# A change to a kernel

A Trainium2 kernel in Tile. Each change is traced through the code before it is run; then its result is given, and at the end why.

## The inputs

From the reference program:

~~~python
D_MODEL = 1024
BATCH = 1
SEQ = 2048
DEPTH = 1
CHUNK = 64
N_HEADS_TOTAL = 16
HEAD_DIM = D_MODEL // N_HEADS_TOTAL
N_HEADS_A = 4
LEFT_CHUNKS = 8
BAND = (LEFT_CHUNKS + 1) * CHUNK
MAX_REL = 128
N_HEADS_B = 4
Q_BLOCK = 128
N_HEADS_C = 8
DECAY_LORA = D_MODEL // 16
AAA_LORA = D_MODEL // 16
GATE_LORA = D_MODEL // 8
WIDTH_A = N_HEADS_A * HEAD_DIM
WIDTH_B = N_HEADS_B * HEAD_DIM
WIDTH_C = N_HEADS_C * HEAD_DIM
MIX_WIDTH = WIDTH_A + WIDTH_B + WIDTH_C
COLS_A = 3 * WIDTH_A
COLS_B = 3 * WIDTH_B + N_HEADS_B
COLS_C = 3 * WIDTH_C + DECAY_LORA + AAA_LORA + GATE_LORA
IN_COLS = COLS_A + COLS_B + COLS_C
C_SPLITS = [int(s) for s in np.cumsum([WIDTH_C, WIDTH_C, WIDTH_C, DECAY_LORA, AAA_LORA])]
D_FF = ((8 * D_MODEL // 3 + 127) // 128) * 128
CONV_W = 3
RMS_EPS = 1e-6
LNX_EPS = 64e-5
NEG_INF = -1e30
kernel_name = "hybrid_chunked_fox_rwkv7_convglu"
_drawn_inputs = setup_inputs
def setup_inputs(seed: int = 0) -> dict:
    key = jax.random.key(seed)
    ks = iter(jax.random.split(key, 32))
    nrm = lambda shape, s: jax.random.normal(next(ks), shape, jnp.float32) * s
    L = DEPTH
    return {
        "x": jax.random.normal(next(ks), (BATCH, SEQ, D_MODEL), jnp.float32),
        "mix_norm_g": 1.0 + nrm((L, D_MODEL), 0.02),
        "w_in": nrm((L, D_MODEL, IN_COLS), D_MODEL ** -0.5),
        "q_norm_a": 1.0 + nrm((L, HEAD_DIM), 0.02),
        "k_norm_a": 1.0 + nrm((L, HEAD_DIM), 0.02),
        "rel_bias": nrm((L, N_HEADS_A, 2 * MAX_REL + 1), 0.5),
        "q_norm_b": 1.0 + nrm((L, HEAD_DIM), 0.02),
        "k_norm_b": 1.0 + nrm((L, HEAD_DIM), 0.02),
        "forget_bias": 3.0 + nrm((L, N_HEADS_B), 0.5),
        "shift_mu": jax.random.uniform(next(ks), (L, COLS_C), jnp.float32),
        "w0": -2.0 + nrm((L, WIDTH_C), 0.5),
        "w2": nrm((L, DECAY_LORA, WIDTH_C), 0.5 * DECAY_LORA ** -0.5),
        "a0": nrm((L, WIDTH_C), 0.1),
        "a2": nrm((L, AAA_LORA, WIDTH_C), AAA_LORA ** -0.5),
        "g2": nrm((L, GATE_LORA, WIDTH_C), GATE_LORA ** -0.5),
        "k_k": 0.85 + nrm((L, N_HEADS_C, HEAD_DIM), 0.05),
        "k_a": 1.0 + nrm((L, N_HEADS_C, HEAD_DIM), 0.05),
        "r_k": nrm((L, N_HEADS_C, HEAD_DIM), 0.1),
        "lnx_g": 1.0 + nrm((L, WIDTH_C), 0.02),
        "lnx_b": nrm((L, WIDTH_C), 0.02),
        "w_out": nrm((L, MIX_WIDTH, D_MODEL), MIX_WIDTH ** -0.5),
        "ffn_norm_g": 1.0 + nrm((L, D_MODEL), 0.02),
        "w_up": nrm((L, D_MODEL, 2 * D_FF), D_MODEL ** -0.5),
        "conv_w": nrm((L, CONV_W, D_FF), CONV_W ** -0.5),
        "conv_b": nrm((L, D_FF), 0.02),
        "w_down": nrm((L, D_FF, D_MODEL), D_FF ** -0.5),
    }
def setup_inputs(seed=0):
    import zlib
    import numpy as np
    out = dict(_drawn_inputs(seed))
    spreads = {}
    factors = {'mix_norm_g': 3.333,
     'q_norm_a': 8.0,
     'k_norm_a': 8.0,
     'rel_bias': 3.243,
     'q_norm_b': 8.0,
     'k_norm_b': 8.0,
     'w2': 2.832,
     'a0': 3.545,
     'k_k': 7.831,
     'lnx_g': 8.0,
     'lnx_b': 7.6,
     'ffn_norm_g': 3.843,
     'conv_b': 5.876}
    for name, (base, spread) in spreads.items():
        noise = np.random.default_rng([zlib.crc32(name.encode()), seed]).standard_normal(out[name].shape)
        drawn = base * np.exp(spread * noise) if base else spread * noise
        out[name] = __import__('jax').numpy.asarray(drawn.astype(out[name].dtype))
    for name, factor in factors.items():
        out[name] = (out[name] * factor).astype(out[name].dtype)
    return out
~~~

## The kernel

This version passes the check below. Parts that the changes do not touch are left out, as marked.

~~~python
import collections
import functools
import itertools
import math
from contextlib import ExitStack
import concourse.bass as bass
import concourse.tile as tile
from concourse import mybir
from concourse._compat import with_exitstack
F32 = mybir.dt.float32
F32R = mybir.dt.float32r
BF16 = mybir.dt.bfloat16
# ... lines 13 to 16 left out
DRAM = bass.MemoryType.DRAM
P = 128
SEQ = 2048
DM = 1024
KT = DM // P
TB = 512
V = lambda nc: nc.vector
# ... lines 24 to 35 stand in the diff
NB = SEQ // TB
DFF = 2816
NF = DFF // P
CHUNK = 64
LN_EPS = 64e-5
RMS_EPS = 1e-6
DECAY = math.exp(-0.5)
# ... lines 43 to 46 left out
for _name, _w in (
    ("mix_g", 8), ("ffn_g", 8), ("mu", 14), ("w0", 4), ("a0", 4), ("k_k", 4), ("k_a", 4),
    ("r_k", 4), ("lnx_g", 4), ("lnx_b", 4), ("qk_g", 4), ("rel0", 4), ("conv_w", 66), ("conv_b", 22),
# ... lines 50 to 56 left out
for _name, _w in (("ident", 128), ("ones", 128), ("blk", 128), ("ident2", 64), ("m12", 256)):
# ... lines 58 to 63 left out
def trunk_kernel(ctx: ExitStack, tc: tile.TileContext, xT, w_in, pp, cst, cau, rel, relr, w2, a2, g2, w_out, w_up, w_down, out, dbg=None):
    nc = tc.nc
    dbg = dbg or {}
    mm = nc.tensor.matmul
    def f(ap):
        return ap.bitcast(F32)
    nc.scalar.preload_act_table_set("natural_log_exp_and_others")
    const = ctx.enter_context(tc.tile_pool(name="const", bufs=1))
    dram = ctx.enter_context(tc.tile_pool(name="dram", bufs=1, space=DRAM))
    pps = const.tile([P, NPP], F32, name="pps")
    csts = const.tile([P, 256], F32, name="csts")
    def par(name, i=0):
        a = PP[name][0] + i
        return pps[:, a : a + 1]
    def cn(name):
        a, b = CC[name]
        return csts[:, a:b] if b <= 256 else cst1[:, a - 256 : b - 256]
    ident = cn("ident")
    eps = const.tile([P, 4], F32, name="eps")
    nc.vector.memset(eps[:, 0:1], RMS_EPS)
    nc.vector.memset(eps[:, 1:2], LN_EPS)
    nc.vector.memset(eps[:, 2:3], 1.0)
# ... lines 86 to 92 stand in the diff
    extD = dram.tile([4, P, EXT], F32, name="extD")
    exttD = dram.tile([4, P, EXTT], F32, name="exttD")
    def split(hi, lo, src, hi_eng=None, lo_eng=None):
# ... lines 96 to 106 stand in the diff
    lzp = p1.enter_context(tc.tile_pool(name="lzp", bufs=2))
    qd = p1.enter_context(tc.tile_pool(name="qd", bufs=2))
    scr = p1.enter_context(tc.tile_pool(name="scr", bufs=2, space=DRAM))
    ps_f = p1.enter_context(tc.tile_pool(name="ps_f", bufs=2, space=PSUM))
    ps_mm = p1.enter_context(tc.tile_pool(name="ps_mm", bufs=3, space=PSUM))
    ps_b = p1.enter_context(tc.tile_pool(name="ps_b", bufs=2, space=PSUM))
    ps_z = p1.enter_context(tc.tile_pool(name="ps_z", bufs=1, space=PSUM))
    def t512(name, tag, dt=F32):
        return (flp if tag == "fl" else t2k).tile([P, TB], dt, name=name, tag=tag, bufs=BUFS[tag])
    x0 = [t512("x0", "fr") for kt in range(KT)]
    for kt in range(KT):
# ... lines 118 to 124 left out
    nc.vector.tensor_scalar(omu, pps[:, mu0 : mu0 + 14], -1.0, 1.0, op0=ALU.mult, op1=ALU.add)
    nwa = c1.tile([P, 8], F32, name="nwa")
    w00 = PP["w0"][0]
    nc.vector.tensor_scalar(nwa, pps[:, w00 : w00 + 8], -1.0, None, op0=ALU.mult)
    oka = c1.tile([P, 4], F32, name="oka")
    ka0 = PP["k_a"][0]
    nc.vector.tensor_scalar(oka, pps[:, ka0 : ka0 + 4], -1.0, 1.0, op0=ALU.mult, op1=ALU.add)
# ... lines 132 to 134 left out
    for c in (0, 2):
        nc.vector.tensor_scalar(qkg[:, c : c + 1], qkg[:, c : c + 1], CHUNK**-0.5, None, op0=ALU.mult)
# ... lines 137 to 167 left out
    def load_w(src, n, lo_eng=None):
        w = src.shape[-1]
        raw = wl.tile([P, n, 1040 // n], F32, name="wraw", tag="wraw", bufs=BUFS["wraw"])
        nc.sync.dma_start(out=raw[:, :, 0:w], in_=src.rearrange("(k p) c -> p k c", p=P))
        hi, lo = (ws.tile([P, n, 1040 // n], F32R, name=m, tag=m, bufs=BUFS["wspl"]) for m in ("whi", "wlo"))
        split(hi[:, :, 0:w], lo[:, :, 0:w], raw[:, :, 0:w], None, lo_eng or LEV['w'](nc))
        return hi, lo
    def project(hT, c0):
        hi, lo = load_w(w_in[:, c0 : c0 + P], KT)
        ps = ps_mm.tile([P, TB], F32, name="mm")
        for kt in range(KT):
# ... lines 179 to 184 left out
        ps = yield from project(hT, CB + j * P)
        m = m or t512(name, "fr")
        nc.scalar.activation(m, ps, AF.Identity, scale=omu[:, j : j + 1])
# ... lines 188 to 194 left out
    def sigmoid(dst, src, bias, scale, rows=slice(0, P)):
        nc.scalar.activation(dst, src, AF.Exp, scale=scale, bias=bias)
        nc.scalar.activation(dst, dst, AF.Ln, bias=one[rows])
        nc.scalar.activation(dst, dst, AF.Exp, scale=-1.0)
    def prepare(b, xs):
        acc = t512("acc", "fl")
        def load(kt):
            if b == 0:
                return x0[kt]
            xt = xtp.tile([P, TB], F32, name="xt", bufs=BUFS["xt"])
            nc.sync.dma_start(out=xt, in_=xT[kt * P : (kt + 1) * P, b * TB : (b + 1) * TB])
            return xt
        for kt in range(KT):
# ... lines 208 to 212 left out
        ps = ps_mm.tile([P, TB], F32, name="mm")
        mm(ps, cn("ones"), acc, start=True, stop=True)
        rsb = xtp.tile([P, TB], F32, name="rsb")
        nc.scalar.activation(rsb, ps, AF.Ln, scale=1.0 / DM, bias=eps[:, 0:1])
        nc.scalar.activation(rsb, rsb, AF.Exp, scale=-0.5)
        def normed(kt):
            xt = load(kt)
# ... lines 220 to 223 left out
    def block_in(xs):
        hT = []
        for kt, xt in enumerate(xs):
            xt = xt() if callable(xt) else xt
# ... lines 228 to 239 left out
    def lora(w, lo, i, rows, pool=ps_mm, name="mm"):
        ps = pool.tile([P, TB], F32, name=name)
        mm(ps, w[rows, i * P : (i + 1) * P], lo[rows, :], start=True, stop=True)
        return ps
    def rwkv_front(b, i, hT, lo, res):
# ... lines 245 to 258 left out
        nc.scalar.activation(Ei, L, AF.Exp, scale=DECAY)
# ... lines 260 to 265 left out
        sps = ps_mm.tile([P, TB], F32, name="mm")
# ... lines 267 to 271 left out
        nc.scalar.activation(rn, rn, AF.Exp, scale=-0.5)
# ... lines 273 to 281 left out
        a4 = "p (a c t) -> p a c t"
# ... lines 283 to 293 left out
        for pp_ in range(0, 4, 2):
            for hp in range(2):
                ps = ps_f.tile([P, 2, 2, P], F32, name="rw")
                rows = slice(hp * 64, hp * 64 + 64)
                for a_ in range(2):
                    for c in range(2):
                        pr = pp_ + a_
# ... lines 301 to 331 left out
        for g in range(4):
            rows = slice(g * 32, g * 32 + 32)
# ... lines 334 to 352 left out
        bps = ps_mm.tile([P, TB], F32, name="mm")
# ... lines 354 to 360 left out
    def rwkv_back(s):
# ... lines 362 to 364 left out
        Y = Yt.rearrange("p (a h d) -> p a h d", a=4, h=2)
        halves = (0, 2)
        UVs, Rs, Y0s, Ws, QAs = {}, {}, {}, {}, {}
        for p0 in halves:
            ps = ps_b.tile([P, 2, 2, 2, 64], F32, name="rw")
            for a_ in range(2):
                pr = p0 + a_
# ... lines 372 to 407 left out
        for p0 in halves:
# ... lines 409 to 413 left out
            for c in range(2):
                rows = slice(c * 64, c * 64 + 64)
                nc.scalar.mul(UVs[p0][rows, :, :, c, :].rearrange("p a h d -> p (a h) d"), ps[rows, :, 1, :], -1.0)
        yield NEED[4]
        for p0 in halves:
            QA = QAs[p0] = t512("QA", "bk").rearrange("p (a c n) -> p a c n", a=2, c=2)
            for c in range(2):
                ps = ps_b.tile([P, 2, P], F32, name="rw")
                rows = slice(c * 64, c * 64 + 64)
# ... lines 423 to 438 left out
        for p0 in halves:
            z = ps_z.tile([P, 2, 2, 2, 64], F32, name="z")
            steps = [(a_, c) for a_ in range(2) for c in range(2)]
            for a_, c in steps:
# ... lines 443 to 446 left out
                ch = (p0 + a_) * 2 + c
# ... lines 448 to 453 left out
        st = sp.tile([P, 8], F32, name="st")
        nc.vector.tensor_reduce(st, Y8, axis=AX.X, op=ALU.add)
        nc.vector.tensor_scalar(st, st, 1.0 / 64, None, op0=ALU.mult)
        nc.vector.tensor_tensor(Y8, Y8, st.unsqueeze(2).to_broadcast([P, 8, 64]), op=ALU.subtract)
# ... lines 458 to 462 left out
        nc.scalar.activation(st2, st2, AF.Exp, scale=-0.5)
        nc.vector.tensor_tensor(Y8, Y8, st2.unsqueeze(2).to_broadcast([P, 8, 64]), op=ALU.mult)
        yield NEED[7]
        ps = ps_b.tile([P, TB], F32, name="rw")
        for pr in range(4):
            nc.tensor.transpose(ps[:, pr * P : (pr + 1) * P], Y[:, pr].rearrange("p h d -> p (h d)"), ident)
        yl = t512("yl", "bp")
        nc.scalar.activation(yl, ps, AF.Identity, scale=par("lnx_g", i), bias=par("lnx_b", i))
        bv = t512("bv", "bp")
        nc.sync.dma_start(out=bv, in_=bD)
        nc.gpsimd.tensor_tensor(yl, yl, bv, op=ALU.add)
        gps = lora(gg, lg, i, slice(0, P), ps_b, "rw")
        nc.vector.tensor_tensor(yl, yl, gps, op=ALU.mult)
        nc.gpsimd.dma_start(out=yD[512 + i * P : 512 + (i + 1) * P, b * TB : (b + 1) * TB], in_=yl)
    def qk_in(b, hT, n):
        ts_ = slice(b * TB, (b + 1) * TB)
        ps = yield from project(hT, (0, 128, 256, 384, 768, 896, 1024, 1152)[n])
        sq = t512("sq", "fl")
        nc.scalar.activation(sq, ps, AF.Square)
        yield 0
        sps = ps_mm.tile([P, TB], F32, name="mm")
        mm(sps, cn("blk"), sq, start=True, stop=True)
        rn = t512("rn", "fl")
        nc.scalar.activation(rn, sps, AF.Ln, scale=1.0 / 64, bias=eps[:, 0:1])
        nc.scalar.activation(rn, rn, AF.Exp, scale=-0.5)
        g = qkg[:, n // 2 : n // 2 + 1]
        nc.vector.scalar_tensor_tensor(rn, ps, g, rn, op0=ALU.mult, op1=ALU.mult)
        qh = t512("qh", "fl", F32R)
        ql = t512("ql", "fl", F32R)
        split(qh, ql, rn)
        nc.sync.dma_start(out=qkD[n, 0, :, ts_], in_=f(qh))
        nc.sync.dma_start(out=qkD[n, 1, :, ts_], in_=f(ql))
    def v_in(b, hT, g):
        c0, n = ((512, 256), (1280, 260))[g]
        whl = [load_w(w_in[hf * 512 : hf * 512 + 512, c0 : c0 + n], 4, nc.vector) for hf in range(2)]
        if g == 1:
            fz = t512("fz", "fl")[0:4, :]
        for tt in range(4):
            ps = ps_mm.tile([P, TB], F32, name="mm")
            tk = slice(tt * P, (tt + 1) * P)
            for kt in range(KT):
                hi, lo = (t[:, kt % 4, 0:n] for t in whl[kt // 4])
                mm(ps[:, 0:n], hT[kt][:, 0, tk], hi, start=(kt == 0), stop=False)
# ... lines 506 to 517 stand in the diff
    def forget(b, z):
        ts_ = slice(b * TB, (b + 1) * TB)
        fb = pps[0:4, PP["fb"][0] : PP["fb"][1]]
        e = t512("fe", "fl")[0:4, :]
        nc.vector.tensor_scalar(z, z, fb, None, op0=ALU.add)
        nc.scalar.activation(e, z, AF.Abs)
        nc.scalar.activation(e, e, AF.Exp, scale=-1.0)
        nc.scalar.activation(e, e, AF.Ln, bias=one[0:4])
        nc.vector.scalar_tensor_tensor(z, z, 0.0, e, op0=ALU.min, op1=ALU.subtract)
        nc.vector.memset(e, 1.0)
        cu = z
        nc.vector.tensor_tensor_scan(cu, e, z, ccar, op0=ALU.mult, op1=ALU.add)
        nc.vector.tensor_copy(out=ccar, in_=cu[:, TB - 1 : TB])
        nc.vector.tensor_scalar(cu, cu, -1.0, None, op0=ALU.mult)
        ch = t512("ch", "fl", F32R)[0:4, :]
        cl = t512("cl", "fl", F32R)[0:4, :]
        split(ch, cl, cu)
        nc.sync.dma_start(out=ckD[:, 0, ts_], in_=f(ch))
        nc.sync.dma_start(out=ckD[:, 1, ts_], in_=f(cl))
# ... lines 537 to 563 left out
    def fill(b, hT, names):
        return pipelined([v_in(b, hT, int(n[1])) if n[0] == "v" else qk_in(b, hT, int(n[1])) for n in names.split()])
    plan = ["q0 q1 v0", "q2 q3", "q4 q5 v1", "q6 q7", ""]
    last = ["", "q0", "q2", "v0", ""]
    def bias_rows():
        for n, src, dst, c0 in ((EXT, rel, extD, 512), (EXTT, relr, exttD, 0)):
            row = wl.tile([4, 1040], F32, name="row", tag="wraw", bufs=BUFS["wraw"])
            nc.sync.dma_start(out=row[:, c0 : c0 + 255], in_=src[:, 1:256])
            flat = slice(1, 512) if c0 else slice(255, EXTT)
            nc.sync.dma_start(out=row[:, n : n + 1], in_=rel[:, 0:1])
            nc.vector.tensor_copy(out=row[:, flat], in_=row[:, n : n + 1].to_broadcast([4, flat.stop - flat.start]))
            if c0:
                nc.vector.tensor_copy(out=row[:, 0:1], in_=row[:, n : n + 1])
            rowD = dram.tile([4, n], F32, name="rowD")
            nc.sync.dma_start(out=rowD, in_=row[:, 0:n])
            for h in range(4):
                nc.sync.dma_start(out=dst[h], in_=rowD[h : h + 1, :].to_broadcast([P, n]))
# ... lines 581 to 583 left out
    for b in range(NB):
        hT = block_in(xs)
        xs = []
        jobs = plan if b + 1 < NB else last
        lo = {}
        for i in range(4):
            res = {}
            weave(
                back,
                lora_in(hT, lo) if i == 0 else (),
                rwkv_front(b, i, hT, lo, res),
                prepare(b + 1, xs) if i == 2 and b + 1 < NB else (),
                fill(b, hT, jobs[i]),
            )
            back = rwkv_back(res)
            if b == 1 and i == 1:
                bias_rows()
    weave(None, fill(b, hT, "q1 q3 v1"))
# ... lines 602 to 617 stand in the diff
    idb = c2.tile([P, P], BF16, name="idb")
    nc.vector.tensor_copy(out=idb, in_=ident)
    caub = c2.tile([P, 2, P], BF16, name="caub")
    cauf = c2.tile([P, 2, P], F32, name="cauf")
    nc.sync.dma_start(out=cauf, in_=cau)
# ... lines 623 to 645 stand in the diff
        QM = qp.tile([70, TB], F32R, name=f"QM{r}")
        for q in (Q2, QM):
            nc.gpsimd.memset(f(q[64:70, :]), 1.0)
        nc.gpsimd.memset(f(QM[64:68, :]), 0.0)
        Qs.append((Q1, Q2, QM))
    def head(n, c=0, parts=1):
# ... lines 652 to 658 stand in the diff
        nc.sync.dma_start(out=f(K1[64:128, ts_]), in_=qkD[qt + 2, 1, rows, ts_])
# ... lines 660 to 680 stand in the diff
            i = qb * 4 + il
            qs = slice(il * P, (il + 1) * P)
            m = M[:, il : il + 1]
            if g == 0:
                j0 = max(0, i - 4)
                nk = (i + 1 - j0) * P
                ps = ps_s.tile([P, 1024], F32, name="s")
                junk = sm.tile([P, 640], BF16, name="sj", bufs=2)
                if nk <= 512:
                    nn = max(nk, 256)
                    mm(ps[:, 0:nn], Q1[0:64, qs], K1[0:64, j0 * P : j0 * P + nn], start=True, stop=True)
                    sv, tv, ja = ps[:, 0:nk], TS[:, h, 640 - nk : 640], junk[:, 0:nk]
                else:
                    for hf in range(2):
                        k0 = j0 * P + hf * 320
                        mm(ps[:, hf * 512 : hf * 512 + 320], Q1[0:64, qs], K1[0:64, k0 : k0 + 320], start=True, stop=True)
                    sv = ps.rearrange("p (a k) -> p a k", a=2)[:, :, 0:320]
                    tv = TS[:, h, :].rearrange("p (a k) -> p a k", a=2)
                    ja = junk.rearrange("p (a k) -> p a k", a=2)
                nc.vector.tensor_tensor_reduce(ja, sv, tv, 1.0, -3e38, op0=ALU.add, op1=ALU.max, accum_out=m)
                yield
            else:
                n_all = (i + 1) * P
                m2 = sm.tile([P, 2], F32, name="m2") if n_all > 1024 else None
                for k0 in range(0, n_all, 1024):
                    nk = min(1024, n_all - k0)
                    ps = ps_s.tile([P, 1024], F32, name="s")
                    for s0 in range(0, nk, 512):
                        n1 = min(512, nk - s0)
                        last = k0 + s0 + n1 == n_all
                        nn = max(n1, 256)
                        mm(ps[:, s0 : s0 + nn], QM[:, qs], K2[:, k0 + s0 : k0 + s0 + nn], start=True, stop=not last)
                        if last:
                            mm(ps[:, s0 + n1 - P : s0 + n1], idb, caub[:, 0, :], start=False, stop=True)
                    mo = m if m2 is None else m2[:, k0 // 1024 : k0 // 1024 + 1]
                    nc.vector.tensor_reduce(mo, ps[:, 0:nk], axis=AX.X, op=ALU.max)
                    yield
                if m2 is not None:
                    nc.vector.tensor_tensor(m, m2[:, 0:1], m2[:, 1:2], op=ALU.max)
        mp = ps_s.tile([P, 1024], F32, name="s")
        nc.tensor.transpose(mp[0:4, 0:P], M, ident)
# ... lines 722 to 736 stand in the diff
        order = [0, 1, 2, 3] + ([-1, -2, -3, -4] if g == 0 else list(range(-1, -4 * qb - 1, -1)))
        order = [jl for jl in order if 4 * qb + jl >= 0]
        for idx, jl in enumerate(order):
            j = 4 * qb + jl
            lo = max(0, jl * P)
            hi = min(TB, jl * P + 640) if g == 0 else TB
            clo, chi = (lo, hi) if hi - lo >= 256 else ((0, 256) if lo == 0 else (256, 512))
            ps = ps_t.tile([P, TB], F32, name="st")
            ks = slice(j * P, (j + 1) * P)
            diag = g == 1 and jl >= 0
            mm(ps[:, clo:chi], K1[:, ks], Q1[:, clo:chi], start=True, stop=False)
# ... lines 748 to 812 stand in the diff
                next(sh, None) if sh else None
# ... lines 814 to 829 stand in the diff
        return ps_x.tile([P, TB], F32, name="ps", tag="ps")
    rsb = [c4.tile([P, 2 * HN], F32, name=f"rsb{b}") for b in range(len(BL))]
    def build(Bs, b, src, tmp):
        n = BL[b][1]
        for j in range(4):
            h1, h2 = src(j), src(j + 4)
            for kt, h in ((j, h1), (j + 4, h2)):
                nc.vector.scalar_tensor_tensor(
                    h[:, 0 : 2 * n], h[:, 0 : 2 * n], par("ffn_g", kt), rsb[b][:, 0 : 2 * n], op0=ALU.mult, op1=ALU.mult
                )
            b11, b12, b21, b22 = h1[:, 0:n], h1[:, n : 2 * n], h2[:, 0:n], h2[:, n : 2 * n]
            t1, t2, t3, t4 = (tmp()[:, 0:n] for _ in range(4))
            nc.gpsimd.tensor_tensor(t3, b22, b12, op=ALU.subtract)
            nc.gpsimd.tensor_tensor(t2, t3, b11, op=ALU.add)
            nc.gpsimd.tensor_tensor(t1, b12, b11, op=ALU.subtract)
            nc.gpsimd.tensor_tensor(t4, t2, b21, op=ALU.subtract)
            for p, o in enumerate((b11, b21, t2, t3, t1, b22, t4)):
                split(Bs[p][:, j, 0, 0:n], Bs[p][:, j, 1, 0:n], o)
                yield
    def factors():
        return [c4.tile([P, 4, 2, HN], F32R, name=f"B{p}") for p in range(7)]
# ... lines 851 to 856 stand in the diff
            ts_ = slice(t0 + hf * n, t0 + hf * n + n)
            cs = slice(hf * n, hf * n + n)
            pss = [bank()[:, 0:n] for ct in range(KT - (todo is not None))]
# ... lines 860 to 877 stand in the diff
                    pss.append(bank()[:, 0:n])
                    for k_ in range(k + 1):
                        add(k_, KT - 1)
                    if b == 1 and hf == 0:
                        Bs = factors()
                        work = build(Bs, 0, lambda kt, done=done: done[kt], tmp3)
                for _ in itertools.islice(work, WPACE):
                    pass
            if hf == 0:
                for _ in work:
                    pass
                Y = [y3.tile([P, 2 * HN], F32, name=f"Y{ct}", bufs=1) for ct in range(KT)]
                for ct in range(KT):
                    nc.sync.dma_start(out=Y[ct][:, 0 : 2 * n], in_=xT[ct * P : (ct + 1) * P, t0 : t0 + 2 * n])
            acc = rsb[b][:, cs]
            for ct in range(KT):
                xt = Y[ct][:, cs]
                nc.vector.tensor_tensor(xt, xt, pss[ct], op=ALU.add)
                nc.sync.dma_start(out=x2D[ct * P : (ct + 1) * P, ts_], in_=xt)
                sq = tmp3()[:, 0:n] if ct else acc
                nc.scalar.activation(sq, xt, AF.Square)
                if ct:
                    (nc.vector if ts_.stop == SEQ else nc.gpsimd).tensor_tensor(acc, acc, sq, op=ALU.add)
            def stats(r=acc, n=n):
                ps = bank()[:, 0:n]
                mm(ps, cn("ones"), r, start=True, stop=True)
                nc.scalar.activation(r, ps, AF.Ln, scale=1.0 / DM, bias=eps[:, 0:1])
                nc.scalar.activation(r, r, AF.Exp, scale=-0.5)
            todo = stats
# ... lines 907 to 921 stand in the diff
    def tmp4():
        return u4.tile([P, HN], F32, name="u", tag="u")
    def up_w(fi):
        raws = []
        for part in range(2):
            raw = raw4([P, KT, P])
            nc.sync.dma_start(out=raw, in_=w_up[fi, part])
            raws.append(raw)
        (a11, a12), (a21, a22) = ((r[:, 0:4], r[:, 4:8]) for r in raws)
        s1, s2, s3, s_4 = (s4.tile([P, 4, P], F32, name="S", tag="S") for _ in range(4))
        nc.gpsimd.tensor_tensor(s1, a21, a22, op=ALU.add)
        nc.gpsimd.tensor_tensor(s2, s1, a11, op=ALU.subtract)
        nc.gpsimd.tensor_tensor(s3, a11, a21, op=ALU.subtract)
        nc.gpsimd.tensor_tensor(s_4, a12, s2, op=ALU.subtract)
        return a11, a12, s2, s3, s1, s_4, a22
    def ffn_up(Bs, left, fi, n):
        def product(p):
            whl = ws4.tile([P, 2, 4, P], F32R, name="wu")
            split(whl[:, 0], whl[:, 1], left[p])
# ... lines 941 to 946 left out
        gt = t4.tile([P, 2 + 2 * HN], F32, name="gt")
        vv = t4.tile([P, 2 * HN], F32, name="vv", bufs=BUFS["vv"])
        u, u3 = tmp4()[:, 0:n], tmp4()[:, 0:n]
        nc.gpsimd.tensor_copy(out=gt[:, 0:2], in_=gcar[:, fi, :])
        nc.scalar.copy(u, product(0))
        nc.vector.tensor_tensor(gt[:, 2 : 2 + n], u, product(1), op=ALU.add)
        p4 = product(6)
        nc.vector.tensor_tensor(u, u, product(2), op=ALU.add)
        nc.vector.tensor_tensor(u3, u, product(3), op=ALU.add)
        nc.vector.tensor_tensor(vv[:, 0:n], u3, p4, op=ALU.subtract)
        ps = product(4)
        nc.vector.tensor_tensor(u, u, ps, op=ALU.add)
        nc.vector.tensor_tensor(vv[:, n : 2 * n], u3, ps, op=ALU.add)
        nc.vector.tensor_tensor(gt[:, 2 + n : 2 + 2 * n], u, product(5), op=ALU.add)
# ... lines 961 to 968 left out
        hid = hb4.tile([P, 2, 2 * HN], F32R, name="hid")
        split(hid[:, 0, 0 : 2 * n], hid[:, 1, 0 : 2 * n], cv)
        return hid
    def down_w(fi):
        raw = raw4([P, DM])
# ... lines 974 to 977 left out
    def ffn_down(acc, grp, n):
        for ct in range(KT):
            ch = slice(ct * P, (ct + 1) * P)
            for hf in range(2):
                cs = slice(hf * n, hf * n + n)
# ... lines 983 to 990 left out
    for b, (t0, n) in enumerate(BL):
        ts_ = slice(t0, t0 + 2 * n)
        acc = [a4.tile([P, 2 * HN], F32, name=f"acc{ct}") for ct in range(KT)]
        for ct in range(KT):
            nc.sync.dma_start(out=acc[ct][:, 0 : 2 * n], in_=x2D[ct * P : (ct + 1) * P, ts_])
        ready, work = [], iter(())
        for fi in range(NF):
            left = left_ if left_ is not None else up_w(fi)
            ready.append(ffn_up(Bs, left, fi, n))
# ... lines 1000 to 1002 left out
            left_ = up_w((fi + 1) % NF) if fi + 1 < NF or b + 1 < len(BL) else None
            if G < len(ready) and fi < NF - G:
# ... lines 1005 to 1007 left out
            if fi % G == 0 and fi < NF - G:
                wds = [down_w(fi + u) for u in range(G)]
        if b + 1 < len(BL):
            t1, n1 = BL[b + 1]
            def load(kt, t1=t1, n1=n1):
                xt = x4.tile([P, 2 * HN], F32, name="x4")
                nc.sync.dma_start(out=xt[:, 0 : 2 * n1], in_=x2D[kt * P : (kt + 1) * P, t1 : t1 + 2 * n1])
                return xt
            Bs = factors()
            work = build(Bs, b + 1, load, tmp4)
        while ready:
            for _ in ffn_down(acc, list(zip(ready, wds)), n):
                for _ in itertools.islice(work, PACE):
                    pass
            ready = ready[G:]
            if ready:
                wds = [down_w(NF - G + u) for u in range(G)]
        for _ in work:
            pass
# ... lines 1027 to 1033 stand in the diff
    import numpy as np
    g = {n: np.asarray(a) for n, a in inputs.items()}
    f32 = np.float32
    def cols(a, n):
        return np.ascontiguousarray(a.reshape(n, P).T)
    pk = np.zeros((P, NPP), f32)
    def put(name, a):
# ... lines 1041 to 1044 left out
    for n, s in (("w0", "w0"), ("a0", "a0"), ("k_k", "k_k"), ("k_a", "k_a"), ("r_k", "r_k"), ("lnx_g", "lnx_g"), ("lnx_b", "lnx_b")):
        put(n, cols(g[s][0].reshape(-1), 4))
    put("qk_g", np.stack([np.concatenate([g[n][0]] * 2) for n in ("q_norm_a", "k_norm_a", "q_norm_b", "k_norm_b")], 1))
    put("rel0", np.broadcast_to(g["rel_bias"][0, :, 0], (P, 4)))
    put("conv_w", np.concatenate([cols(g["conv_w"][0, t], NF) for t in range(3)], 1))
    put("conv_b", cols(g["conv_b"][0], NF))
# ... lines 1051 to 1053 left out
    ck[:, slice(*CC["ident"])] = p_ == t_
    ck[:, slice(*CC["ones"])] = 1.0
    ck[:, slice(*CC["blk"])] = p_ // 64 == t_ // 64
    ck[:, slice(*CC["ident2"])] = p_ % 64 == t_[:, :64]
    strict, upto = np.where(p_ % 64 < t_[:, :64], f32(1), f32(0)), np.where(p_ % 64 <= t_[:, :64], f32(1), f32(0))
    ck[:, slice(*CC["m12"])] = np.concatenate(
# ... lines 1060 to 1079 left out
def kernel(**inputs):
# ... lines 1081 to 1086 left out
    for name in _INS:
        arrays[f"in_{name}_dram"] = data[name]
        args.append(nc.dram_tensor(f"in_{name}_dram", data[name].shape, F32, kind="ExternalInput").ap())
    args.append(nc.dram_tensor("out_0_dram", OUT, F32, kind="ExternalOutput").ap())
# ... lines 1091 to 1094 left out
~~~

## The check

Each version is built for the chip and then run in the instruction-level simulator with its race detector on. The run must end, and the outputs must be finite and agree with the reference within bounds. A version can fail by a data race, a semaphore race, a deadlock, NaN or inf, wrong values, a read of memory that it has not written, or a refusal by the build. The simulator fills memory that was never written with NaN and refuses most reads of bytes that still belong to an earlier tile. Tile gives a tile its slot at its first write; tiles of one tag take their slots in the order in which the code first writes them, while other ready work may be reordered; a deadlock over slots is found when the kernel is built.

## Change 1, to the kernel above

~~~diff
--- before.py
+++ after.py
@@ -24,12 +24,16 @@
 G_ = lambda nc: nc.gpsimd
 LEV = {'acc': G_, 'w': G_, 'kka': V, 'kf': V, 'rk': V, 'n': V, 'l': V}
 NEED = (8, 8, 8, 8, 8, 8, 8, 32)
-AHEAD = 3
+AHEAD = 4
 XG = 4
-BUFS = {"fr": 8, "bk": 8, "bp": 4, "fl": 5, "wraw": 3, "wspl": 2, "xt": 4, "pr": 6, "st": 4, "raw": 3, "yh": 6, "xr": 3, "tmp": 5, "wu": 3, "s4": 4, "hid": 4, "x4": 4, "vv": 1}
+BUFS = {"fr": 8, "bk": 8, "bp": 4, "fl": 5, "wraw": 3, "wspl": 2, "xt": 4, "pr": 3, "p2": 6, "vs": 1, "st": 4, "raw": 3, "yh": 5, "xr": 3, "tmp": 5, "wu": 4, "s4": 4, "hid": 4, "x4": 3, "vv": 1}
 PACE = 1
 KSTAT = 1
 WPACE = 5
+QQ = lambda nc: nc.scalar
+BQ = lambda nc: nc.scalar
+PVL = lambda nc, i: (nc.vector, nc.gpsimd)[i % 2]
+PVH = lambda nc, i: None
 BL = ((0, 344), (688, 340), (1368, 340))
 HN = 344
 OUT = (1024, 2048)
@@ -86,7 +90,8 @@
     nc.vector.memset(eps[:, 3:4], -1.0)
     one = eps[:, 2:3]
     qkD = dram.tile([8, 2, P, SEQ], F32, name="qkD")
-    vD = dram.tile([2, SEQ, 256], F32, name="vD")
+    vA = dram.tile([4, P, 16, 64], F32, name="vA")
+    vB = dram.tile([4, 2, P, 16, 64], F32, name="vB")
     ckD = dram.tile([4, 2, SEQ], F32, name="ckD")
     yD = dram.tile([DM, SEQ], F32, name="yD")
     x2D = dram.tile([DM, SEQ], F32, name="x2D")
@@ -96,11 +101,11 @@
         (hi_eng or nc.scalar).copy(hi, src) if (hi_eng or nc.scalar) is nc.scalar else hi_eng.tensor_copy(out=hi, in_=src)
         (lo_eng or nc.vector).tensor_tensor(lo, src, f(hi), op=ALU.subtract)
     p1 = ExitStack()
-    hTp = p1.enter_context(tc.tile_pool(name="hTp", bufs=1))
-    xtp = p1.enter_context(tc.tile_pool(name="xtp", bufs=1))
-    ws = p1.enter_context(tc.tile_pool(name="ws", bufs=1))
-    wl = p1.enter_context(tc.tile_pool(name="wl", bufs=1))
-    flp = p1.enter_context(tc.tile_pool(name="flp", bufs=BUFS["fl"]))
+    hTp = p1.enter_context(tc.tile_pool(name="hTp", bufs=1, side="right"))
+    xtp = p1.enter_context(tc.tile_pool(name="xtp", bufs=1, side="right"))
+    ws = p1.enter_context(tc.tile_pool(name="ws", bufs=1, side="right"))
+    wl = p1.enter_context(tc.tile_pool(name="wl", bufs=1, side="right"))
+    flp = p1.enter_context(tc.tile_pool(name="flp", bufs=BUFS["fl"], side="right"))
     sp = p1.enter_context(tc.tile_pool(name="sp", bufs=4))
     t2k = p1.enter_context(tc.tile_pool(name="t2k", bufs=1))
     c1 = p1.enter_context(tc.tile_pool(name="c1", bufs=1))
@@ -506,12 +511,23 @@
                 mm(ps[:, 0:n], hT[kt][:, 0, tk], lo, start=False, stop=False)
                 mm(ps[:, 0:n], hT[kt][:, 1, tk], hi, start=False, stop=(kt == KT - 1))
             yield 12
-            vs = qd.tile([P, 260], F32, name="vs", bufs=2)
-            nc.scalar.copy(vs[:, 0:n], ps[:, 0:n])
-            nc.sync.dma_start(out=vD[g, b * TB + tt * P : b * TB + (tt + 1) * P, :], in_=vs[:, 0:256])
+            if g == 0:
+                vs = qd.tile([P, 4, 64], F32, name="vs", tag="vs", bufs=BUFS["vs"])
+                nc.scalar.copy(vs, ps[:, 0:256].rearrange("p (h d) -> p h d", h=4))
+                nc.sync.dma_start(out=vA[:, :, b * 4 + tt, :].rearrange("h p d -> p h d"), in_=vs)
+            else:
+                vs = qd.tile([P, 2, 256], F32R, name="vs", tag="vs", bufs=BUFS["vs"])
+                split(vs[:, 0], vs[:, 1], ps[:, 0:256])
+                for s in range(2):
+                    nc.sync.dma_start(
+                        out=vB[:, s, :, b * 4 + tt, :].rearrange("h p d -> p h d"),
+                        in_=f(vs[:, s]).rearrange("p (h d) -> p h d", h=4),
+                    )
             if g == 1:
+                lf = sp.tile([P, 4], F32, name="lf")
+                nc.scalar.copy(lf, ps[:, 256:260])
                 lfp = ps_f.tile([P, TB], F32, name="rw")
-                nc.tensor.transpose(lfp[0:4, 0:P], vs[:, 256:260], ident)
+                nc.tensor.transpose(lfp[0:4, 0:P], lf, ident)
                 nc.scalar.copy(fz[:, tk], lfp[0:4, 0:P])
         if g == 1:
             forget(b, fz)
@@ -602,16 +618,21 @@
     weave(back, fill(b, hT, "q4 q5 q6 q7"))
     p1.close()
     p3 = ExitStack()
-    c3 = p3.enter_context(tc.tile_pool(name="c3", bufs=1, side="right"))
+    c3 = p3.enter_context(tc.tile_pool(name="c3", bufs=1))
+    yhp = p3.enter_context(tc.tile_pool(name="yhp", bufs=BUFS["yh"]))
     p2 = ExitStack()
-    w3 = p2.enter_context(tc.tile_pool(name="w3", bufs=2, side="right"))
-    cA = p2.enter_context(tc.tile_pool(name="cA", bufs=1))
-    hd0 = p2.enter_context(tc.tile_pool(name="hd0", bufs=1))
-    qp = p2.enter_context(tc.tile_pool(name="qp", bufs=1))
-    sm = p2.enter_context(tc.tile_pool(name="sm", bufs=3))
+    hd0 = p2.enter_context(tc.tile_pool(name="hd0", bufs=1, side="right"))
+    qp = p2.enter_context(tc.tile_pool(name="qp", bufs=1, side="right"))
+    sm = p2.enter_context(tc.tile_pool(name="sm", bufs=3, side="right"))
+    w3 = p2.enter_context(tc.tile_pool(name="w3", bufs=1))
     c2 = p2.enter_context(tc.tile_pool(name="c2", bufs=1))
     hd1 = p2.enter_context(tc.tile_pool(name="hd1", bufs=1))
-    pt = p2.enter_context(tc.tile_pool(name="pt", bufs=BUFS["pr"]))
+    vb = p2.enter_context(tc.tile_pool(name="vb", bufs=1))
+    pt = p2.enter_context(tc.tile_pool(name="pt", bufs=2))
+    pA = ExitStack()
+    cA = pA.enter_context(tc.tile_pool(name="cA", bufs=1, side="right"))
+    va = pA.enter_context(tc.tile_pool(name="va", bufs=1, side="right"))
+    prA = pA.enter_context(tc.tile_pool(name="prA", bufs=AHEAD + 2, side="right"))
     ps_s = p2.enter_context(tc.tile_pool(name="ps_s", bufs=1, space=PSUM))
     ps_t = p2.enter_context(tc.tile_pool(name="ps_t", bufs=BUFS["st"], space=PSUM))
     ps_o = p2.enter_context(tc.tile_pool(name="ps_o", bufs=2, space=PSUM))
@@ -623,23 +644,27 @@
     nc.vector.tensor_copy(out=caub, in_=cauf)
     TS = cA.tile([P, 4, 640], F32, name="TS")
     TR = cA.tile([P, 4, 256], F32, name="TR")
-    def bias(h):
+    def bias(h, q):
         a = extD[h].rearrange("q j -> (q j)")[127 : 127 + P * (EXT - 1)]
-        nc.sync.dma_start(out=TS[:, h, :], in_=a.rearrange("(q j) -> q j", q=P)[:, 0:640])
+        q.dma_start(out=TS[:, h, :], in_=a.rearrange("(q j) -> q j", q=P)[:, 0:640])
         a = exttD[h].rearrange("q j -> (q j)")[127 : 127 + P * (EXTT - 1)]
-        nc.sync.dma_start(out=TR[:, h, :], in_=a.rearrange("(q j) -> q j", q=P)[:, 0:256])
+        q.dma_start(out=TR[:, h, :], in_=a.rearrange("(q j) -> q j", q=P)[:, 0:256])
         nc.gpsimd.memset(TS[0:64, h, 576:640], NEG)
         nc.gpsimd.memset(TS[64:128, h, 0:64], NEG)
+        nc.vector.tensor_scalar(TR[:, h, :], TR[:, h, :], par("rel0", h), None, op0=ALU.subtract)
         nc.gpsimd.memset(TR[64:128, h, 0:64], NEG)
     NQ = 4
     KVs, Qs = [], []
     for r, hd in enumerate((hd0, hd1)):
         K1 = hd.tile([P, SEQ], F32R, name=f"K1{r}")
         K2 = hd.tile([70, SEQ], F32R, name=f"K2{r}")
-        V = hd.tile([P, 16, P], F32, name=f"V{r}")
+        VA = va.tile([P, 16, P], F32, name=f"VA{r}")
+        V = vb.tile([P, 16, P], F32R, name=f"V{r}")
+        VL = vb.tile([P, 16, 64], F32R, name=f"VL{r}")
         nc.gpsimd.memset(f(K2[64:68, :]), 1.0)
-        nc.gpsimd.memset(V[:, :, 64:128], 1.0)
-        KVs.append((K1, K2, V))
+        nc.gpsimd.memset(VA[:, :, 64:128], 1.0)
+        nc.gpsimd.memset(f(V[:, :, 64:128]), 1.0)
+        KVs.append((K1, K2, VA, V, VL))
     for r in range(NQ):
         Q1 = qp.tile([P, TB], F32R, name=f"Q1{r}")
         Q2 = qp.tile([70, TB], F32R, name=f"Q2{r}")
@@ -652,7 +677,7 @@
         g, h = divmod(n, 4)
         qt, hp = g * 4 + h // 2, h % 2
         rows = slice(hp * 64, hp * 64 + 64)
-        K1, K2, V = KVs[n % 2]
+        K1, K2, VA, V, VL = KVs[n % 2]
         ts_ = slice(c * SEQ // parts, (c + 1) * SEQ // parts)
         js = slice(c * 16 // parts, (c + 1) * 16 // parts)
         nc.sync.dma_start(out=f(K1[0:64, ts_]), in_=qkD[qt + 2, 0, rows, ts_])
@@ -660,21 +685,25 @@
         nc.sync.dma_start(out=f(K2[0:64, ts_]), in_=qkD[qt + 2, 0, rows, ts_])
         if g == 1:
             nc.sync.dma_start(out=f(K2[68:70, ts_]), in_=ckD[h, :, ts_])
-        nc.sync.dma_start(out=V[:, js, 0:64], in_=vD[g, ts_, h * 64 : h * 64 + 64].rearrange("(j p) d -> p j d", p=P))
-    def queries(n, qb):
+            for s, t in enumerate((V, VL)):
+                nc.sync.dma_start(out=f(t[:, js, 0:64]), in_=vB[h, s, :, js, :])
+        else:
+            nc.sync.dma_start(out=VA[:, js, 0:64], in_=vA[h, :, js, :])
+    def queries(n, qb, q=None):
+        q = q or nc.sync
         g, h = divmod(n, 4)
         qt, hp = g * 4 + h // 2, h % 2
         rows = slice(hp * 64, hp * 64 + 64)
         tq = slice(qb * TB, (qb + 1) * TB)
         Q1, Q2, QM = Qs[(n * 4 + qb) % NQ]
-        nc.sync.dma_start(out=f(Q1[0:64, :]), in_=qkD[qt, 0, rows, tq])
-        nc.sync.dma_start(out=f(Q1[64:128, :]), in_=qkD[qt, 0, rows, tq])
-        nc.sync.dma_start(out=f(Q2[0:64, :]), in_=qkD[qt, 1, rows, tq])
+        q.dma_start(out=f(Q1[0:64, :]), in_=qkD[qt, 0, rows, tq])
+        q.dma_start(out=f(Q1[64:128, :]), in_=qkD[qt, 0, rows, tq])
+        q.dma_start(out=f(Q2[0:64, :]), in_=qkD[qt, 1, rows, tq])
         if g == 1:
-            nc.sync.dma_start(out=f(QM[0:64, :]), in_=qkD[qt, 0, rows, tq])
+            q.dma_start(out=f(QM[0:64, :]), in_=qkD[qt, 0, rows, tq])
     def shift(n, qb):
         g, h = divmod(n, 4)
-        K1, K2, V = KVs[n % 2]
+        K1, K2, VA, V, VL = KVs[n % 2]
         Q1, Q2, QM = Qs[(n * 4 + qb) % NQ]
         M = sm.tile([P, 4], F32, name="M")
         for il in range(4):
@@ -722,15 +751,17 @@
         nc.vector.scalar_tensor_tensor(
             Q2[64:68, :].rearrange("o (i q) -> o i q", q=P),
             mp[0:4, 0:P].unsqueeze(1).to_broadcast([4, 4, P]),
-            -1.0,
-            ident[0:4, 0:4].unsqueeze(2).to_broadcast([4, 4, P]),
-            op0=ALU.mult,
+            par("rel0", h)[0:4] if g == 0 else 0.0,
+            nid[:, :, 0:1].to_broadcast([4, 4, P]),
+            op0=ALU.subtract,
             op1=ALU.mult,
         )
+    nid = c2.tile([4, 4, 1], F32, name="nid")
+    nc.vector.tensor_scalar(nid[:, :, 0], ident[0:4, 0:4], -1.0, None, op0=ALU.mult)
     pending = collections.deque()
     def attend(n, qb):
         g, h = divmod(n, 4)
-        K1, K2, V = KVs[n % 2]
+        K1, K2, VA, V, VL = KVs[n % 2]
         Q1, Q2, QM = Qs[(n * 4 + qb) % NQ]
         ex = 68 if g == 0 else 70
         ops = ps_o.tile([P, TB], F32, name="o")
@@ -748,65 +779,80 @@
             mm(ps[:, clo:chi], K2[0:ex, ks], Q2[0:ex, clo:chi], start=False, stop=not diag)
             if diag:
                 mm(ps[:, lo : lo + P], idb, caub[:, 1, :], start=False, stop=True)
-            pr = pt.tile([P, TB], F32, name="pr")
+            last = idx == len(order) - 1
             if g == 0:
                 n0, n1 = max(lo, jl * P), min(hi, jl * P + 256)
                 if n1 > n0:
-                    nr = pt.tile([P, 256], F32, name="nr", bufs=2)
                     a0 = n0 - jl * P
-                    nc.vector.tensor_tensor(nr[:, 0 : n1 - n0], ps[:, n0:n1], TR[:, h, a0 : a0 + n1 - n0], op=ALU.add)
-                    nc.scalar.activation(pr[:, n0:n1], nr[:, 0 : n1 - n0], AF.Exp)
-                f0 = max(lo, jl * P + 256)
+                    nc.vector.tensor_tensor(ps[:, n0:n1], ps[:, n0:n1], TR[:, h, a0 : a0 + n1 - n0], op=ALU.add)
+                pr = prA.tile([P, TB], F32, name="pr")
                 e0 = min(hi, jl * P + 576)
-                if e0 > f0:
-                    nc.scalar.activation(pr[:, f0:e0], ps[:, f0:e0], AF.Exp, bias=par("rel0", h))
+                nc.scalar.activation(pr[:, lo:e0], ps[:, lo:e0], AF.Exp)
                 if hi > e0:
                     nc.gpsimd.memset(pr[0:64, e0:hi], 0.0)
-                    nc.scalar.activation(pr[64:128, e0:hi], ps[64:128, e0:hi], AF.Exp, bias=par("rel0", h)[64:128])
+                    nc.scalar.activation(pr[64:128, e0:hi], ps[64:128, e0:hi], AF.Exp)
+                def products(j=j, cs=slice(lo, hi), pr=pr, first=idx == 0, last=last):
+                    mm(ops[:, cs], VA[:, j, :], pr[:, cs], start=first, stop=last)
             else:
+                pr = ptB[0].tile([P, TB], F32, name="pr")
+                for z0, z1 in ((clo, lo), (hi, chi)):
+                    if z1 > z0:
+                        nc.gpsimd.memset(pr[:, z0:z1], 0.0)
                 nc.scalar.activation(pr[:, lo:hi], ps[:, lo:hi], AF.Exp)
-            def weigh(idx=idx, j=j, lo=lo, hi=hi, pr=pr):
-                mm(ops[:, lo:hi], V[:, j, :], pr[:, lo:hi], start=(idx == 0), stop=(idx == len(order) - 1))
-                if idx == len(order) - 1:
+                pw = ptB[0].tile([P, 2, TB], F32R, name="pw", bufs=BUFS["p2"])
+                split(pw[:, 0, clo:chi], pw[:, 1, clo:chi], pr[:, clo:chi], PVH(nc, idx), PVL(nc, idx))
+                def products(j=j, cs=slice(clo, chi), pw=pw, first=idx == 0, last=last):
+                    mm(ops[:, cs], V[:, j, :], pw[:, 0, cs], start=first, stop=False)
+                    mm(ops[0:64, cs], VL[:, j, :], pw[:, 0, cs], start=False, stop=False)
+                    mm(ops[:, cs], V[:, j, :], pw[:, 1, cs], start=False, stop=last)
+            def weigh(products=products, last=last):
+                products()
+                if last:
                     finish(g, h, qb, ops)
             pending.append(weigh)
             if len(pending) > AHEAD:
                 pending.popleft()()
             yield len(order)
     def finish(g, h, qb, ops):
-        rl = pt.tile([64, TB], F32, name="rl", bufs=2)
+        rl = pt.tile([64, TB], F32, name="rl")
         nc.scalar.activation(rl, ops[64:128, :], AF.Ln)
         nc.scalar.activation(rl, rl, AF.Exp, scale=-1.0)
-        yo = pt.tile([64, TB], F32, name="yo", bufs=2)
+        yo = pt.tile([64, TB], F32, name="yo")
         nc.vector.tensor_tensor(yo, ops[0:64, :], rl, op=ALU.mult)
         nc.gpsimd.dma_start(out=yD[g * 256 + h * 64 : g * 256 + h * 64 + 64, qb * TB : (qb + 1) * TB], in_=yo)
-    wo = c3.tile([P, 2, KT, DM], F32R, name="wo")
-    def load_wo(kt):
-        raw = w3.tile([P, DM], F32, name="wor")
+    wo = {kt: c3.tile([P, 2, DM], F32R, name=f"wo{kt}") for kt in (4, 5, 6, 7, 0, 1)}
+    def load_wo(kt, pool):
+        raw = pool.tile([P, DM], F32, name="wor", tag="raw")
         nc.sync.dma_start(out=raw, in_=w_out[kt * P : (kt + 1) * P, :])
-        split(wo[:, 0, kt, :], wo[:, 1, kt, :], raw)
+        split(wo[kt][:, 0], wo[kt][:, 1], raw)
     units = [(n, qb) for n in range(8) for qb in range(4)]
     shifts = [shift(*u) for u in units]
     head(0, 0, 4)
-    queries(*units[0])
-    bias(0)
+    queries(*units[0], QQ(nc))
+    bias(0, BQ(nc))
     head(0, 1, 4)
-    queries(*units[1])
+    queries(*units[1], QQ(nc))
     for u in range(2):
         for _ in shifts[u]:
             pass
     for c in (2, 3):
         head(0, c, 4)
-        queries(*units[c])
+        queries(*units[c], QQ(nc))
     for h in range(1, 4):
-        bias(h)
+        bias(h, BQ(nc))
+    ptB = []
     for u, (n, qb) in enumerate(units):
+        if (n, qb) == (4, 0):
+            while pending:
+                pending.popleft()()
+            pA.close()
+            ptB.append(p2.enter_context(tc.tile_pool(name="ptB", bufs=BUFS["pr"], side="right")))
         if qb == 1 and n + 1 < 8:
             head(n + 1)
         sh = shifts[u + 2] if u + 2 < len(units) else ()
         k = 0
         for step, total in enumerate(attend(n, qb)):
-            if step == AHEAD and 4 <= u + 3 < len(units):
+            if step == min(AHEAD, total - 1) and 4 <= u + 3 < len(units):
                 queries(*units[u + 3])
             k += 8
             while k >= total:
@@ -814,16 +860,16 @@
                 k -= total
         for _ in sh:
             pass
-        if qb == 3:
-            load_wo(n)
+        if qb == 3 and n < 6:
+            load_wo((n + 4) % KT, w3)
     while pending:
         pending.popleft()()
     p2.close()
     p4 = ExitStack()
-    wr4 = p4.enter_context(tc.tile_pool(name="wr4", bufs=BUFS["raw"]))
-    c4 = p4.enter_context(tc.tile_pool(name="c4", bufs=1))
+    wr4 = p4.enter_context(tc.tile_pool(name="wr4", bufs=BUFS["raw"], side="right"))
+    c4 = p4.enter_context(tc.tile_pool(name="c4", bufs=1, side="right"))
     ps_x = p4.enter_context(tc.tile_pool(name="ps_x", bufs=8, space=PSUM))
-    y3 = p3.enter_context(tc.tile_pool(name="y3", bufs=2, side="right"))
+    y3 = p3.enter_context(tc.tile_pool(name="y3", bufs=2))
     def raw4(shape):
         return wr4.tile(shape, F32, name="raw", tag="raw")
     def bank():
@@ -851,6 +897,8 @@
     def tmp3():
         return y3.tile([P, HN], F32, name="tmp", tag="tmp", bufs=BUFS["tmp"])
     work, todo, Y = iter(()), None, None
+    for kt in (2, 3):
+        wo[kt] = y3.tile([P, 2, DM], F32R, name=f"wo{kt}", bufs=1)
     for b, (t0, n) in enumerate(BL):
         done = Y
         for hf in range(2):
@@ -860,18 +908,20 @@
             yhs = []
             def add(k, ct):
                 kt, ch = (k + 4) % KT, slice(ct * P, (ct + 1) * P)
-                mm(pss[ct], wo[:, 0, kt, ch], yhs[k][:, 0], start=(k == 0), stop=False)
-                mm(pss[ct], wo[:, 0, kt, ch], yhs[k][:, 1], start=False, stop=False)
-                mm(pss[ct], wo[:, 1, kt, ch], yhs[k][:, 0], start=False, stop=(k == KT - 1))
+                mm(pss[ct], wo[kt][:, 0, ch], yhs[k][:, 0], start=(k == 0), stop=False)
+                mm(pss[ct], wo[kt][:, 0, ch], yhs[k][:, 1], start=False, stop=False)
+                mm(pss[ct], wo[kt][:, 1, ch], yhs[k][:, 0], start=False, stop=(k == KT - 1))
             for k in range(KT):
                 kt = (k + 4) % KT
                 yr = raw4([P, HN])[:, 0:n]
                 nc.sync.dma_start(out=yr, in_=yD[kt * P : (kt + 1) * P, ts_])
-                yh = y3.tile([P, 2, HN], F32R, name="yh", bufs=BUFS["yh"])[:, :, 0:n]
+                yh = yhp.tile([P, 2, HN], F32R, name="yh")[:, :, 0:n]
                 split(yh[:, 0], yh[:, 1], yr)
                 yhs.append(yh)
                 for ct in range(len(pss)):
                     add(k, ct)
+                if b == 0 and hf == 0 and k in (2, 3):
+                    load_wo(k, wr4)
                 if k == KSTAT and todo is not None:
                     todo()
                     todo = None
@@ -907,15 +957,15 @@
     for _ in work:
         pass
     p3.close()
-    a4 = p4.enter_context(tc.tile_pool(name="a4", bufs=1))
+    s4 = p4.enter_context(tc.tile_pool(name="s4", bufs=BUFS["s4"]))
     ws4 = p4.enter_context(tc.tile_pool(name="ws4", bufs=BUFS["wu"]))
-    wd4 = p4.enter_context(tc.tile_pool(name="wd4", bufs=2))
-    s4 = p4.enter_context(tc.tile_pool(name="s4", bufs=BUFS["s4"]))
-    hb4 = p4.enter_context(tc.tile_pool(name="hb4", bufs=BUFS["hid"]))
     u4 = p4.enter_context(tc.tile_pool(name="u4", bufs=4))
     t4 = p4.enter_context(tc.tile_pool(name="t4", bufs=2))
+    wd4 = p4.enter_context(tc.tile_pool(name="wd4", bufs=2))
+    hb4 = p4.enter_context(tc.tile_pool(name="hb4", bufs=BUFS["hid"]))
+    a4 = p4.enter_context(tc.tile_pool(name="a4", bufs=1))
     x4 = p4.enter_context(tc.tile_pool(name="x4", bufs=BUFS["x4"]))
-    gcar = a4.tile([P, NF, 2], F32, name="gcar")
+    gcar = s4.tile([P, NF, 2], F32, name="gcar", bufs=1)
     nc.vector.memset(gcar, 0.0)
     G = 2
     cw0, cb0 = PP["conv_w"][0], PP["conv_b"][0]
@@ -1027,7 +1077,7 @@
         for ct in range(KT):
             nc.sync.dma_start(out=out[ct * P : (ct + 1) * P, ts_], in_=acc[ct][:, 0 : 2 * n])
     p4.close()
-    for name, t in (("yD", yD), ("x2D", x2D), ("qkD", qkD), ("vD", vD), ("ckD", ckD)):
+    for name, t in (("yD", yD), ("x2D", x2D), ("qkD", qkD), ("yD", yD), ("ckD", ckD)):
         if name in dbg:
             nc.sync.dma_start(out=dbg[name], in_=t)
 def lay_out(inputs):
~~~

### Trace

**Step 1. The diff in order.**
- Constants: `AHEAD` 3→4; `BUFS` changes `pr`, `p2`, `vs`, `yh`, `wu`, `x4`; adds queue and engine choosers.
- DRAM: `vD` becomes `vA` [4,P,16,64] and `vB` [4,2,P,16,64].
- Phase-1 pools: five move to the right side.
- `v_in`: `vs` gets two shapes under one tag with one slot; `lf` is new.
- Phase-2 pools: sides swapped, new `yhp`, `vb`, and `pA` holding `cA`, `va`, `prA`.
- `bias`: a queue argument, and `TR` minus `rel0`.
- K/V: `VA` for g=0; `V`, `VL` in F32R for g=1.
- `queries`: queue argument. `shift`: new scalar and `nid`.
- `attend`: bias added in PSUM, split weights for g=1, `products` closures.
- `wo`: a dict, six early tiles and two late. Unit loop: `pA.close()`, `ptB`, new query step.
- Phases 3 and 4: sides, `yhp`, two late loads, `gcar` in `s4`, debug tuple.

**Step 2. V layout.** Does a token land where it is read? The write is `vA[:, :, b * 4 + tt, :]`, partition p, so token b·512+tt·128+p goes to j=b·4+tt. For b=0,tt=0 j=0; b=2,tt=1 j=9; b=3,tt=3 j=15. The old read was `"(j p) d -> p j d"` with the same j and p. The new read `vA[h, :, js, :]` gives [128,n,64] for `VA[:, js, 0:64]`; `vB[h, s, :, js, :]` feeds `V` for s=0 and `VL` for s=1, matching `split(vs[:, 0], vs[:, 1], ...)`. All 16 j are written before phase 2, and no `vD` reader remains in the printed lines.

**Step 3. `vs` and `lf`.** Slot bytes are max(1024, 2048), one slot. Each `vs` has its reads emitted (DMAs) before the next tile's first write, so the slot is freed by earlier work. The low half reads one PSUM input, `ps[:, 0:256]`, plus SBUF `f(hi)`, which respects the one-PSUM-input rule. `lf` copies columns 256:260 of a 260-column result, and transposes [128,4] into `lfp[0:4, 0:P]`. Those bytes are written.

**Step 4. Algebra of the rel0 shift.** Q2 row il is (M − rel0)·(−ident) = rel0 − M. Far keys give exp(s + rel0 − M), as the former activation bias did. Near keys add TR − rel0, giving exp(s + TR − M). Does the subtraction spoil the mask? The last `memset(TR[64:128, h, 0:64], NEG)` follows the subtraction in program order, and Tile orders that overlapping write. For g=1 the scalar is 0.0, giving −M. F32R rounding of rel0 − M is common to all keys of a query, so it cancels in the normalisation. Operands: PSUM `mp` at partition 0, SBUF `par(...)[0:4]` and `nid`, both partition 0. `nid` is written before any shift generator is advanced.

**Step 5. `attend`, g=0.** First trip jl=0: lo=0, hi=512, e0=512; DVE rewrites ps[0:256] in place (fp32, a legal PSUM write), ACT exponentiates 0:512. jl=3: lo=384, hi=512, n0:n1=384:512, a0=0. jl=−1: n0:n1=0:128, a0=128, hi=512, e0=448; 448:512 gets the memset on rows 0–63 and exp on 64–127. jl=−4: hi=128, e0=64, no near part. Thus [lo,hi) of `pr` is always written. The score group is already stopped when DVE writes, and Tile orders same-bank accesses of two engines, so no collision opens. `start=first` covers all 512 columns.

**Step 6. `attend`, g=1.** jl=0..2 need no padding for width ≥256. jl=3 has clo=256, lo=384: `memset(pr[:, 256:384], 0.0)` precedes the split, so the matmul adds zero there. Does the 64-row product disturb bits? The idx=0 first matmul has start over partitions 0–127 and 512 columns; `mm(ops[0:64, cs], VL...)` has start False and adds on quadrants 0 and 1. The ones columns see hi and lo weights, so the denominator is the full weight; only lo·lo is dropped. The V ones and VL values have writers: `memset(f(V[:, :, 64:128]), 1.0)` and `head`. GpSimd gets only SBUF operands in the split.

**Step 7. Ring depths.** After each append at most 4 closures stay, so 4 waiting plus the new tile is 5 of `prA`'s 6 slots and 5 of `pw`'s 6. `pr` in `ptB` dies at the split. `ops`: a unit's first write comes after the previous unit's last weigh, and `finish` is emitted then; two slots suffice. PSUM: 2+4+2 = 8 banks.

**Step 8. Query slots.** `step == min(AHEAD, total - 1)`: a 4-step unit triggers at step 3, longer ones at 4, so no unit is skipped. At unit u it writes slot (u+3)%4, that of u−1, all of whose score matmuls are emitted; weighs read no Q. Shift u+3 runs during u+1, later. ACT-queue loads of `qkD` and `extD` are ordered by Tile.

**Step 9. Closing `pA`.** At (4,0) pending is drained first, so all reads of `VA` and g=0 `pr` are emitted. Does a later shift read TS? Units from 16 on take the g=1 branch. `head(4)` at n=3 fills V and VL in `vb`, not in `va`. The right stack is hd0, qp, sm, cA, va, prA, so the close pops the top three, and `ptB` takes their place before its first use. `p3.close()` later pops only left pools.

**Step 10. `wo`.** n=0..5 load kt 4,5,6,7,0,1. kt 2 and 3 are loaded at k=2,3 of the first pass, and read at k=6,7. The raw tile is 4096 B in `wr4`'s shared tag. With five `yh`, the delayed column reads `yhs[0..1]` at k=1, both still held.

**Step 11. Space, in bytes.**
- Phase 2: 49152+13760+16384+24576+2752+4096+1824+16384+24576+8192+43008 = 204704, with about 1700 constants 206400 of about 212,800.
- Phase 3: 49152+13760+16384+22016+6880+12288+8256+77056 = 205792, about 207490 with constants.
- Phase 4 grows by 4096 (`wu`) and shrinks by 2752 (`x4`), net +1344. The sum without `cv` is near 206560; a hidden `cv` of two slots would make about 212060. The line allocating it is left out, so this total cannot be closed.

`x4` with three slots holds the pair h1,h2 that one j of `build` needs; the previous pair's last splits are emitted before the next pair's loads.

**Step 12. Weighing.** No printed line breaks. The riskiest new access is the reuse of `pA`'s bytes by `ptB`; `pending.popleft()()` before `pA.close()` closes it. The remaining doubt is phase-4 space, an H. The forecast is a pass.

Verdict before the run: it passes the check (chance of passing: 84 in 100).

### Result

The version passed the check.

## Why change 1 passed

A near version produced NaN or inf:

~~~text
NonfiniteError: dt.float32@st_11579_set:[[512, 128], [1, 256]]_acted has 1 nonfinite elements, 0.0030517578125%
~~~

From that version to this one:

~~~diff
--- before.py
+++ after.py
@@ -787,8 +787,9 @@
                     nc.vector.tensor_tensor(ps[:, n0:n1], ps[:, n0:n1], TR[:, h, a0 : a0 + n1 - n0], op=ALU.add)
                 pr = prA.tile([P, TB], F32, name="pr")
-                nc.scalar.activation(pr[:, lo:hi], ps[:, lo:hi], AF.Exp)
-                e0 = max(lo, jl * P + 576)
+                e0 = min(hi, jl * P + 576)
+                nc.scalar.activation(pr[:, lo:e0], ps[:, lo:e0], AF.Exp)
                 if hi > e0:
                     nc.gpsimd.memset(pr[0:64, e0:hi], 0.0)
+                    nc.scalar.activation(pr[64:128, e0:hi], ps[64:128, e0:hi], AF.Exp)
                 def products(j=j, cs=slice(lo, hi), pr=pr, first=idx == 0, last=last):
                     mm(ops[:, cs], VA[:, j, :], pr[:, cs], start=first, stop=last)
~~~

The sliding-window edge in `attend` is the easiest place to break. `M` excludes old keys for late queries: `nc.gpsimd.memset(TS[64:128, h, 0:64], NEG)`. In the transposed scores those are key rows 0–63, queries `e0:hi`, and `TR` puts no mask there, so such a score may exceed `M` without bound.

The near version ran `nc.scalar.activation(pr[:, lo:hi], ps[:, lo:hi], AF.Exp)` over them and zeroed the corner only afterwards. The message reports one nonfinite element in an `acted` output of 128×256; 1/32768 is exactly the printed percentage. Width 256 occurs at jl=2, which has no such corner, and at jl=−3 (lo=0, hi=256, e0=192), so jl=−3 is the likely tile, though the message does not name it.

Here `e0 = min(hi, jl * P + 576)` stops the full-height exponential at the edge, and only rows 64–127 are exponentiated beyond it. Rows 0–63 get zero without an exponential. The kernel before the change had the same split. The rule, that an inf in an activation's output fails even if overwritten later, comes from the message; that the corner lies outside `M` comes from the code.

On a chip. No chip run of this version is shown, and a pass in the simulator leaves that open.

The trace in hindsight. The forecast was right. Step 5 decides the case: its bounds recount correctly (jl=−1: e0=448; jl=−4: hi=128, e0=64), and it notes "448:512 gets the memset on rows 0–63 and exp on 64–127". It asked only whether every element of `pr` is written, though, not whether each exponent is bounded by `M`, so the risk that broke the near version was left unasked. Step 12 ranked the reuse of `pA`'s bytes by `ptB` as riskiest instead.

Step 11's sums recount (204704 and 205792); its open phase-4 total rested on a left-out line, and the pass settles that the pools fit. The constants' size there was an estimate.

To carry over. When a softmax's exponentials are merged or re-split around a masked corner, check for every range that the subtracted maximum covers the scores exponentiated there; zeroing the corner afterwards does not undo an overflow that the checker has already seen.
